# Gated spatial-mixing layer followed by sliding-window attention layer with sinks

A Trainium2 kernel in Tile, and a series of changes to it. Each change is traced through the code, then its result is given.

The kernel splits the fp32 operands of its large projections into a rounded part and a residue, and `mm3` forms these products from three matmuls each into one PSUM bank. The first layer (`v_layer`, `uz_layer`, `out_layer`) forms its big products from seven block products, whose operand sums are built in `sch` and similar tiles and whose results are combined after each group of steps. The second layer projects queries, keys and gates, runs `Unit` objects for windowed softmax with a sink, and projects back in `out_b0` and `out_b1`. Loads and stores run mostly on the Sync queue, splits on Scalar and Vector, small sums on Vector and GpSimd. Tiles share slots by tag, and waits are generated from the traced reads and writes of each tile.

## The inputs

The reference program's inputs, by name, type and shape:

~~~text
x: float32 [1, 1024, 1024]
a_w_in: float32 [1, 1024, 6144]
a_ln_g: float32 [1, 2048]
a_ln_b: float32 [1, 2048]
a_w_s: float32 [1, 8, 128, 128]
a_b_s: float32 [1, 8, 128]
a_w_out: float32 [1, 2048, 1024]
a_pre_g: float32 [1, 1024]
a_post_g: float32 [1, 1024]
kv_norm_g: float32 [1024]
w_k: float32 [1024, 256]
w_v: float32 [1024, 256]
b_w_in: float32 [1, 1024, 2048]
b_sinks: float32 [1, 16]
b_w_out: float32 [1, 1024, 1024]
b_pre_g: float32 [1, 1024]
b_post_g: float32 [1, 1024]
~~~

## The kernel

This version passes the check below. Parts that the changes do not touch are left out, as marked.

~~~python
from contextlib import ExitStack
import concourse.bass as bass
import concourse.tile as tile
from concourse import mybir
from concourse._compat import with_exitstack
F32 = mybir.dt.float32
F32R = mybir.dt.float32r
BF16 = mybir.dt.bfloat16
U32 = mybir.dt.uint32
AF = mybir.ActivationFunctionType
ALU = mybir.AluOpType
P = 128
D = 1024
S = 1024
TH = 512
NH = S // TH
KT = D // P
AW = 2048
CT = AW // P
G = 8
NB = S // P
EPS = 1e-6
G_PRE, G_LNG, G_LNB, G_KV, G_BPRE = 0, 8, 24, 40, 48
N_GAIN = 56
C_ID, C_BIAS, C_MERGE, C_PREV, C_QS = 0, 128, 640, 768, 896
N_CONST = 898
def step(*gens):
    for g in gens:
        next(g, None)
def chain(*gens):
    for g in gens:
        yield from g
def drain(g):
    for _ in g:
        pass
# ... lines 36 to 55 left out
):
    nc = tc.nc
    PS = bass.MemoryType.PSUM
    big = ctx.enter_context(tc.tile_pool(name="big", bufs=1))
    const = ctx.enter_context(tc.tile_pool(name="const", bufs=1))
    wpool = ctx.enter_context(tc.tile_pool(name="wpool", bufs=2))
    st = ctx.enter_context(tc.tile_pool(name="st", bufs=2))
    psum = ctx.enter_context(tc.tile_pool(name="psum", bufs=4, space=PS))
    dram = ctx.enter_context(tc.tile_pool(name="dram", bufs=1, space=bass.MemoryType.DRAM))
    def bank(tag, name):
        return psum.tile([P, 512], F32, tag=tag, name=name)
    h1d = [[dram.tile([P, D], F32, name=f"h1d{h}_{t}") for t in range(4)] for h in range(NH)]
    gn = const.tile([P, N_GAIN], F32, name="gn")
    nc.scalar.dma_start(out=gn, in_=gains)
    ident = const.tile([P, P], F32, name="ident")
    ones = const.tile([P, P], F32, name="ones")
    nc.vector.memset(ones, 1.0)
    small = const.tile([P, 5], F32, name="small")
# ... lines 74 to 76 left out
    def raw_tile(name):
        return wpool.tile([P, 1024], F32, tag="raw", name=f"raw_{name}", bufs=3)
    def wload(src, name):
        raw = raw_tile(name)
        nc.sync.dma_start(out=raw, in_=src)
        return raw
    def split(hi, lo, src):
        nc.scalar.activation(hi, src, AF.Copy)
        nc.vector.tensor_tensor(lo, src, hi.bitcast(F32), ALU.subtract)
    def split_scaled(hi, lo, src, g):
        nc.scalar.activation(hi, src, AF.Copy, scale=g)
        nc.vector.scalar_tensor_tensor(lo, src, g, hi.bitcast(F32), ALU.mult, ALU.subtract)
    class Weights:
        def __init__(self):
            self.order = []
            q, z = ([(wqz[i, m], "q") for m in range(8)] for i in range(2))
            kv = [(wkv[kp], f"kv{kp}") for kp in range(4)]
            self.order += q + kv + z + kv + q + z
            self.order += [(wo_b[gd, cp], "") for gd in range(2) for cp in range(4)]
            self.raw, self.done, self.at = [], [], 0
        def load(self, i):
            while len(self.raw) <= min(i, len(self.order) - 1):
                n = len(self.raw)
                src, kind = self.order[n]
                self.raw.append(wload(src, f"w{n}"))
        def split(self, i):
            while len(self.done) <= min(i, len(self.order) - 1):
                n = len(self.done)
                self.load(n)
                raw, kind = self.raw[n], self.order[n][1]
                hi = wpool.tile([P, 1024], F32R, tag="whi", name=f"whi{n}")
                lo = wpool.tile([P, 1024], F32R, tag="wlo", name=f"wlo{n}")
                halves = [slice(kk * 512, kk * 512 + 512) for kk in range(2)]
                if kind == "q":
                    rv = raw.rearrange("p (k c) -> p k c", k=KT)
                    g = gn[:, G_BPRE:G_BPRE + KT].unsqueeze(2).broadcast_to([P, KT, P])
                    nc.gpsimd.tensor_tensor(rv, rv, g, ALU.mult)
                if kind[:2] == "kv":
                    for kk, cs in enumerate(halves):
                        split_scaled(hi[:, cs], lo[:, cs], raw[:, cs], gain(G_KV, 2 * int(kind[2:]) + kk))
                else:
                    split(hi, lo, raw)
                self.done.append((hi, lo))
        def get(self):
            self.split(self.at)
            self.at += 1
            return self.done[self.at - 1]
        def ahead(self):
            self.split(self.at)
            self.load(self.at + 1)
    def gain(c, k):
        return gn[:, c + k:c + k + 1]
    weights = Weights()
    def wnext():
        w = weights.get()
        weights.ahead()
        return w
    def mm3(out, a_hi, a_lo, b_hi, b_lo, start, stop):
        nc.tensor.matmul(out, lhsT=a_hi, rhs=b_hi, start=start, stop=False, skip_group_check=True)
        nc.tensor.matmul(out, lhsT=a_hi, rhs=b_lo, start=False, stop=False, skip_group_check=True)
        nc.tensor.matmul(out, lhsT=a_lo, rhs=b_hi, start=False, stop=stop, skip_group_check=True)
    def pair(tag, name):
        return (big.tile([P, KT, TH], F32R, tag=tag + "a", name=name + "_hi"),
                big.tile([P, KT, TH], F32R, tag=tag + "b", name=name + "_lo"))
    def rstd(dst, ss, name, n=4):
        nc.vector.tensor_scalar(dst, ss, 1.0 / D, EPS, ALU.mult, ALU.add)
        nc.gpsimd.tensor_tensor(dst, dst, nhalf[:, :n], ALU.pow)
    def sumsq(acc, src, name):
        j = st.tile([P, src.shape[-1]], BF16, tag="junk", name=f"junk_{name}", bufs=1)
        nc.scalar.activation(j, src, AF.Square, accum_out=acc)
    def load_tok(src, name):
        t = st.tile([P, D], F32, tag="xt", name=name)
        nc.sync.dma_start(out=t, in_=src)
        return t
    def xrow(h, t):
        return x[h * TH + t * P:h * TH + (t + 1) * P, :]
    HT = KT // 2
    def add(out, a, b, op, eng=None):
        (eng or nc.vector).tensor_tensor(out, a, b, op)
    def copy(out, a):
        nc.scalar.activation(out, a, AF.Copy)
    def xrow(h, t):
        return x[h * TH + t * P:h * TH + (t + 1) * P, :]
    class Ring:
        def __init__(self, *places):
            self.places, self.at = places, 0
        def take(self, name):
            self.at += 1
            return self.places[(self.at - 1) % len(self.places)](name)
    def raw_of(pool, tag, bufs):
        return lambda name: pool.tile([P, 1024], F32, tag=tag, name=f"{tag}_{name}", bufs=bufs)
    def pair_of(pool, t, bufs):
        return lambda name: [pool.tile([P, 1024], F32R, tag=t + e, name=f"{t}{e}_{name}", bufs=bufs)
                             for e in ("hi", "lo")]
    def split_piece(ring, src, name):
        hi, lo = (t[:, 0:src.shape[-1]] for t in ring.take(name))
        split(hi, lo, src)
        return hi, lo
    def load(t, src):
        nc.sync.dma_start(out=t, in_=src)
        return t
    def sum_tile(name):
        return st.tile([P, 1024], F32, tag="xt", name=name)
    SLOT = {1: "P2a", 2: "P2b", 6: "P0a", 5: "P0b", 7: "P3a", 4: "P3b"}
    T = {}
    def t_alloc(m):
        if m in SLOT:
            t = big.tile([P, 2, HT, TH], F32R, tag=SLOT[m], name=f"T{m}")
            T[m] = (t[:, 0], t[:, 1])
        else:
            T[m] = tuple(big.tile([P, HT, TH], F32R, tag=f"P1_{i}", name=f"T{m}_{i}") for i in range(2))
    rx = [const.tile([P, 4], F32, name=f"rx{h}") for h in range(NH)]
    r1 = [const.tile([P, 4], F32, name=f"r1_{h}") for h in range(NH)]
    mv = const.tile([P, NB, 2], F32, name="mv")
    ve = const.tile([P, NB], F32, name="ve")
    vd = dram.tile([NB, P, AW], F32, name="vd")
    td = {m: dram.tile([8, P, TH], F32, name=f"td{m}") for m in range(1, 8)}
    def x_stats(h, raws):
        ss = const.tile([P, 4], F32, name=f"ssx{h}")
        for t in range(4):
            xs = load(raws.take(f"xs{h}_{t}"), xrow(h, t))
            sumsq(ss[:, t:t + 1], xs, f"x{h}_{t}")
            if t < 3:
                yield
        rstd(rx[h], ss, f"x{h}")
        yield
    bc = const.tile([P, NH, TH], F32, tag="gpost", name="bc")
    def broadcast_rstd():
        for h in range(NH):
            dg = sum_tile(f"dg{h}")[:, 0:512].rearrange("p (a b) -> p a b", a=4)
            for j in range(4):
                nc.vector.tensor_scalar(dg[:, j], ident, rx[h][:, j:j + 1], None, ALU.mult)
            ps = bank("s", f"bc{h}")
            nc.tensor.matmul(ps, lhsT=ones, rhs=dg.rearrange("p a b -> p (a b)"), start=True, stop=True)
            copy(bc[:, h], ps)
    uv_ctx = ExitStack()
    uv = uv_ctx.enter_context(tc.tile_pool(name="uv", bufs=1, reuse_waits="tile"))
    def shared(i, shape, dtype, name):
        return uv.tile(shape, dtype, tag=f"shared{i}", name=name)
    def v_layer(ahead):
        vp_ctx = ExitStack()
        vp = vp_ctx.enter_context(tc.tile_pool(name="vp", bufs=1, reuse_waits="tile"))
# ... lines 219 to 221 left out
        xa = big.tile([P, 2, HT, TH], F32, tag="P3b", name="xa")
        xb = big.tile([P, HT, TH], F32, tag="P1_1", name="xb")
        tch = big.tile([P, HT, TH], F32, tag="P1_0", name="tch")
        sch = None
        def xload(dst, l, j, k0, n):
            src = xT[(l * HT + k0) * P:(l * HT + k0 + n) * P, j * TH:(j + 1) * TH]
            nc.sync.dma_start(out=dst[:, k0:k0 + n], in_=src.rearrange("(k p) t -> p k t", p=P))
        def g(l, k):
            return gain(G_PRE, l * HT + k)
        def x22(u, name):
            r = raws.take(name).rearrange("p (k t) -> p k t", k=2)
            src = xT[(HT + 2 * u) * P:(HT + 2 * u + 2) * P, TH:2 * TH]
            nc.sync.dma_start(out=r, in_=src.rearrange("(k p) t -> p k t", p=P))
            return r
        def t_split(m, u, src):
            ks = slice(2 * u, 2 * u + 2)
            split(T[m][0][:, ks], T[m][1][:, ks], src)
        def t_prep(m, u):
            if u == 0:
                t_alloc(m)
            ks = (2 * u, 2 * u + 1)
            if m in (1, 2):
                l = m - 1
                src = xa[:, 0] if m == 1 else xb
                for k in ks:
                    split_scaled(T[m][0][:, k], T[m][1][:, k], src[:, k], g(l, k))
            elif m == 5:
                for k in ks:
                    nc.scalar.activation(xa[:, 0, k], xa[:, 0, k], AF.Copy, scale=g(0, k))
                    nc.vector.scalar_tensor_tensor(tch[:, k], xa[:, 1, k], g(0, k), xa[:, 0, k],
                                                   ALU.mult, ALU.subtract)
                t_split(m, u, tch[:, ks[0]:ks[0] + 2])
            elif m == 6:
                r = x22(u, f"x22a{u}")
                for i, k in enumerate(ks):
                    nc.vector.scalar_tensor_tensor(tch[:, k], r[:, i], g(1, k), tch[:, k], ALU.mult, ALU.subtract)
                t_split(m, u, tch[:, ks[0]:ks[0] + 2])
            elif m == 7:
                t = xa[:, 0, ks[0]:ks[0] + 2]
                add(t, tch[:, ks[0]:ks[0] + 2], t, ALU.subtract)
                t_split(m, u, t)
            elif m == 4:
                for k in ks:
                    nc.vector.scalar_tensor_tensor(tch[:, k], xb[:, k], g(1, k), tch[:, k], ALU.mult, ALU.subtract)
                t_split(m, u, tch[:, ks[0]:ks[0] + 2])
            else:
                r = x22(u, f"x22c{u}")
                for i, k in enumerate(ks):
                    split_scaled(T[m][0][:, k], T[m][1][:, k], r[:, i], g(1, k))
        def s_prep(Q, m, u):
            def raw(i, n):
                return load(raws.take(f"{Q}{m}{u}_{i}{n}"), wv_in[2 * Q + i, n])
            name = f"{Q}{m}{u}"
            if m in (1, 2, 4):
                return split_piece(pieces, raw(m // 4, u + 2 * (m > 1)), name)
            s = sch[:, 2 * u:2 * u + 2].rearrange("p a b -> p (a b)")
            if m == 5:
                add(s, raw(1, u), raw(1, 2 + u), ALU.add)
            elif m == 6:
                add(s, s, raw(0, u), ALU.subtract)
            elif m == 7:
                s3 = raw(1, 2 + u)
                add(s3, s3, s, ALU.subtract)
                s = s3
            else:
                add(s, raw(0, 2 + u), s, ALU.subtract)
            return split_piece(pieces, s, name)
        stats = vp.tile([P, NB, 4, 6], F32, name="bst")
        def emit(slot_, i, j, t, Q):
            qd = 2 * Q + i
            nc.vector.bn_stats(stats[:, 4 * j + t, qd], slot_)
            nc.scalar.dma_start(out=vd[4 * j + t, :, qd * 512:(qd + 1) * 512], in_=slot_)
        def done(out, src, i, j, t, Q):
            nc.scalar.activation(out, src, AF.Gelu_apprx_tanh, scale=rx[j][:, t:t + 1])
            emit(out, i, j, t, Q)
        ORDER = (1, 2, 5, 6, 7, 4, 3)
        steps = [(Q, m, u) for Q in range(2) for m in ORDER for u in range(2)]
        ready = {}
        def prep(n):
            nonlocal sch
            if n >= len(steps):
                return
            Q, m, u = steps[n]
            if (m, u) == (5, 0):
                sch = big.tile([P, HT, TH], F32, tag="P1_2", name=f"sch{Q}")
            if Q == 0:
                t_prep(m, u)
            ready[n] = s_prep(Q, m, u)
        t_alloc(1)
        xload(xa[:, 0], 0, 0, 0, 1)
        r0 = raws.take("v0")
        load(r0[:, 0:512], wv_in[0, 0][:, 0:512])
        xload(xa[:, 0], 0, 0, 1, 1)
        load(r0[:, 512:1024], wv_in[0, 0][:, 512:1024])
        xload(xa[:, 0], 0, 0, 2, 2)
        p0 = pieces.take("v0")
        for k in range(2):
            cs = slice(k * 512, k * 512 + 512)
            split_scaled(T[1][0][:, k], T[1][1][:, k], xa[:, 0, k], g(0, k))
            split(p0[0][:, cs], p0[1][:, cs], r0[:, cs])
        ready[0] = p0
        r1_ = load(raws.take("v1"), wv_in[0, 1])
        for k in range(2, 4):
            split_scaled(T[1][0][:, k], T[1][1][:, k], xa[:, 0, k], g(0, k))
        ready[1] = split_piece(pieces, r1_, "v1")
        xload(xb, 1, 0, 0, 2)
        prep(2)
        xload(xb, 1, 0, 2, 2)
        side = chain(x_stats(0, raws), x_stats(1, raws))
        bank_b = bank_c = None
        ahead = iter(ahead)
        a1, e6, e67 = [], None, []
        for n, (Q, m, u) in enumerate(steps):
            if u == 0:
# ... lines 336 to 362 left out
            for t in range(4):
# ... lines 364 to 370 left out
                elif m == 6:
                    if t == 0:
                        e6 = big.tile([P, 4, TH], F32, tag="P1_3", name=f"ve6_{Q}")
# ... lines 374 to 399 left out
    def uz_layer():
        w = pair_of(wpool, "w", 2)
        def half_of(i):
            def take(name):
                t = shared(i, [P, 2, 1024], F32R, f"uzhilo{i}_{name}")
                return [t[:, 0], t[:, 1]]
            return take
        pieces = Ring(w, half_of(0), w, half_of(1))
        slots, taken = [], [0]
        def slot():
            taken[0] += 1
            return slots[(taken[0] - 1) % len(slots)]
        quads = [(g, zz) for g in range(G) for zz in range(2)]
        raws, ops, acc = {}, {}, {}
        def fetch(q):
            if q < len(quads):
                g, zz = quads[q]
                raws[q] = [wload(wuz_in[zz, 2 * g + i], f"uz{q}_{i}") for i in range(2)]
        def prep1(q):
            if q >= len(quads):
                return
            r0, r1 = raws[q]
            ops[q] = {}
            hi, lo = split_piece(pieces, r0, f"g1_{q}")
            for i, m in enumerate((1, 2)):
                ops[q][m] = (hi[:, i * 512:(i + 1) * 512], lo[:, i * 512:(i + 1) * 512])
        def prep2(q):
            if q >= len(quads):
                return
            r0, r1 = raws[q]
            a11, a12, a21, a22 = (r[:, i * 512:(i + 1) * 512] for r in (r0, r1) for i in range(2))
            f, f2 = sum_tile(f"f{q}"), sum_tile(f"f2_{q}")
            s2, s1 = f[:, 0:512], f[:, 512:1024]
            s3, s4 = f2[:, 0:512], f2[:, 512:1024]
            eng = nc.gpsimd if q else nc.vector
            add(s1, a21, a22, ALU.add, eng)
            add(s2, s1, a11, ALU.subtract, eng)
            hi, lo = split_piece(pieces, f, f"g2_{q}")
            for i, m in enumerate((6, 5)):
                ops[q][m] = (hi[:, i * 512:(i + 1) * 512], lo[:, i * 512:(i + 1) * 512])
            add(s3, a11, a21, ALU.subtract, eng)
            add(s4, a12, s2, ALU.subtract, eng)
            raws[q] = (f2, a22)
        def prep3(q):
            if q >= len(quads):
                return
            f2, a22 = raws.pop(q)
            hi, lo = split_piece(pieces, f2, f"g3_{q}")
            for i, m in enumerate((7, 3)):
                ops[q][m] = (hi[:, i * 512:(i + 1) * 512], lo[:, i * 512:(i + 1) * 512])
            ops[q][4] = split_piece(pieces, a22, f"g4_{q}")
        def product(q, m, ps, first):
            hi, lo = ops[q][m]
            for k in range(HT):
                cs = slice(k * P, (k + 1) * P)
                mm3(ps, hi[:, cs], lo[:, cs], T[m][0][:, k], T[m][1][:, k], first and k == 0, k == HT - 1)
        def scale(s, j):
            add(s, s, bc[:, j], ALU.mult)
        grp = {}
        def group_consts(g):
            d = grp[g] = {}
            d["vg"] = vg = big.tile([P, NB, 256], F32, tag="P1_2", name=f"vg{g}")
            nc.sync.dma_start(out=vg, in_=vd[:, :, g * 256:(g + 1) * 256].rearrange("n p c -> p n c"))
            d["wc"] = wc = up.tile([P, P], F32, tag="wc", name=f"wc{g}", bufs=2)
            nc.sync.dma_start(out=wc, in_=ws_t[:, g])
            bsb = up.tile([P, P], F32, tag="bsb", name=f"bsb{g}", bufs=1)
# ... lines 466 to 470 left out
            for i in range(2):
                t1 = up.tile([P, P], F32, tag=f"t1{i}", name=f"t1_{g}{i}", bufs=1)
                nc.vector.scalar_tensor_tensor(t1, ps, gain(G_LNB, 2 * g + i), bsb, ALU.mult, ALU.add)
                d["t1"].append(t1)
        def normalise(g):
            vg = grp[g]["vg"]
            for n in range(NB):
                nc.vector.tensor_scalar(vg[:, n], vg[:, n], mv[:, n, 0:1], ve[:, n:n + 1], ALU.subtract, ALU.mult)
# ... lines 479 to 489 left out
        def finish(g, i, j):
            z = grp[g][1][i, j]
            nc.scalar.activation(z, z, AF.Silu)
            add(z, z, grp[g][0][i, j], ALU.mult)
            m = {(0, 0): 1, (1, 0): 2, (1, 1): 3}.get((i, j))
            if m:
                nc.sync.dma_start(out=td[m][g], in_=z)
        def sums(g):
            z = grp[g][1]
            for m, d, a, b in ((5, (0, 1), (0, 1), (0, 0)), (6, (1, 1), (1, 1), (0, 1)),
                               (7, (0, 0), (1, 1), (0, 0)), (4, (1, 0), (1, 0), (1, 1))):
                add(z[d], z[a], z[b], ALU.subtract, nc.gpsimd)
                nc.sync.dma_start(out=td[m][g], in_=z[d])
        def second(q, c):
            a = bank("s", f"ua{q}")
            product(q, 2, a, True)
            add(c[0, 0], c[0, 0], a, ALU.add)
            scale(c[0, 0], 0)
# ... lines 508 to 514 left out
        up = up_ctx.enter_context(tc.tile_pool(name="up", bufs=1, reuse_waits="tile"))
        more = up.tile([P, 6, TH], F32, name="uz_slots")
        four = big.tile([P, 4, TH], F32, tag="P1_3", name="uz_slots4")
# ... lines 518 to 589 left out
    def post_gain(src, name):
        g = const.tile([P, D], F32, tag="gpost", name=name)
        nc.sync.dma_start(out=g, in_=src.partition_broadcast(P))
        return g
    def yo_alloc(tags, name):
        t = [big.tile([P, 2, D], F32, tag=f"P1_{i}", name=f"{name}_{i}") for i in tags]
        return [t[i // 2][:, i % 2] for i in range(4)]
    def load_tok(src, name):
        t = st.tile([P, D], F32, tag="xt", name=name)
        nc.sync.dma_start(out=t, in_=src)
        return t
    def evac_out(yo, ss, ps, t, gd, gp, name):
        cs = slice(gd * 512, gd * 512 + 512)
        sumsq(ss[:, gd, t:t + 1], ps, f"{name}_{gd}_{t}")
        nc.vector.tensor_tensor(yo[:, cs], ps, gp[:, cs], ALU.mult)
    def chain_a(h, yo, ss, xs=None):
        r = const.tile([P, 4], F32, tag="rpa", name=f"rpa{h}")
        nc.vector.tensor_tensor(r, ss[:, 0], ss[:, 1], ALU.add)
        rstd(r, r, f"pa{h}")
        s1 = const.tile([P, 4], F32, tag="s1", name=f"s1_{h}")
        for t in range(4):
            xt = xs[t] if xs else load_tok(xrow(h, t), f"xa{h}_{t}")
            nc.vector.scalar_tensor_tensor(yo[t], yo[t], r[:, t:t + 1], xt, ALU.mult, ALU.add)
            nc.sync.dma_start(out=h1d[h][t], in_=yo[t])
            sumsq(s1[:, t:t + 1], yo[t], f"h1{h}_{t}")
            yield
        rstd(r1[h], s1, f"h1{h}")
        yield
    def norm_h1(h, n, yo=None):
        for t in range(4):
            if yo is None:
                xt = load_tok(h1d[h][t], f"hb{h}_{t}")
                src = xt
            else:
                xt = st.tile([P, D], F32, tag="xt", name=f"hb{h}_{t}")
                src = yo[t]
            nc.vector.tensor_scalar(xt, src, r1[h][:, t:t + 1], None, ALU.mult)
            yield
            for kq in range(2):
                ps = bank("s", f"nt{h}_{t}_{kq}").rearrange("p (k t) -> p k t", k=4)
                for k in range(4):
                    c = (kq * 4 + k) * P
                    nc.tensor.transpose(ps[:, k], xt[:, c:c + P], ident)
                sl = (slice(None), slice(kq * 4, kq * 4 + 4), slice(t * P, (t + 1) * P))
                split(n[0][sl], n[1][sl], ps)
            yield
    def out_layer():
        op_ctx = ExitStack()
        op = op_ctx.enter_context(tc.tile_pool(name="op", bufs=1, reuse_waits="tile"))
        gp = post_gain(a_post, "gpa")
        sch = op.tile([P, 8, TH], F32, name="scho")
        hl = [big.tile([P, 4, 1024], F32R, tag=t, name=f"ohilo{t}") for t in ("P0a", "P0b")]
        more = [big.tile([P, 4, 1024], F32, tag=t, name=f"oraw{t}") for t in ("P2a", "P2b")]
        w, raw = pair_of(wpool, "w", 2), raw_of(wpool, "raw", 3)
        def at(t, i, n):
            return lambda name: [t[:, j] for j in range(i, i + n)] if n > 1 else t[:, i]
        t_raws = Ring(*[at(more[0], i, 1) for i in range(4)])
        own = [at(more[1], i, 1) for i in range(4)]
        s_raws = Ring(*(([raw] * 3 + own) * 3 + own + [raw] * 3 + own))
        t_pieces = Ring(at(hl[0], 0, 2), at(hl[0], 2, 2), at(hl[1], 0, 2))
        s_pieces = Ring(w, at(hl[1], 2, 2), w)
        tmps = Ring(raw_of(op, "tmp", 2))
        def t_prep(m, u):
            t = t_raws.take(f"t{m}{u}")
            load(t.rearrange("p (a b) -> p a b", a=2), td[m][2 * u:2 * u + 2].rearrange("a p b -> p a b"))
            return split_piece(t_pieces, t, f"t{m}{u}")
        def fetch(dst, u, i, l):
            src = wo_a[i, 2 * u:2 * u + 2, :, l * 512:(l + 1) * 512]
            return load(dst.rearrange("p (c d) -> p c d", c=2), src.rearrange("c p d -> p c d"))
        def s_view(u):
            return sch[:, 2 * u:2 * u + 2].rearrange("p a b -> p (a b)")
        def s_prep(m, u):
            i, l = {1: (0, 0), 2: (0, 1), 3: (0, 1), 5: (0, 0), 6: (0, 0)}.get(m, (1, 1))
            r = s_raws.take(f"o{m}{u}")
            fetch(r, u, i, l)
            s = s_view(u)
            if m == 6:
                add(s, s, r, ALU.subtract)
            elif m == 7:
                d = tmps.take(f"o{m}{u}")
                add(d, r, s, ALU.subtract)
                s = d
            elif m == 5:
                d = tmps.take(f"o{m}{u}")
                add(d, s, r, ALU.add)
                s = d
            elif m == 3:
                add(s, r, s, ALU.subtract)
            else:
                s = r
            if m == 2:
                a22 = s_raws.take(f"o1_{u}")
                fetch(a22, u, 1, 1)
                add(s_view(u), s_view(u), a22, ALU.add)
            return split_piece(s_pieces, s, f"s{m}{u}")
        steps = [(m, u) for m in (1, 2, 6, 7, 4, 5, 3) for u in range(4)]
        ready = {}
        def prep(n):
            if n < len(steps):
                ready[n] = (t_prep(*steps[n]), s_prep(*steps[n]))
        yo = [None, None]
        ss = [const.tile([P, 2, 4], F32, name=f"ssa{h}") for h in range(2)]
        side = iter(())
        half = [slice(0, 512), slice(512, 1024)]
        def done(t, i, j, dst):
            sumsq(ss[j][:, i, t:t + 1], dst, f"oa{i}{j}_{t}")
            add(dst, dst, gp[:, half[i]], ALU.mult)
        prep(0)
        prep(1)
        for u in range(4):
            fetch(s_view(u), u, 1, 0)
        for n, (m, u) in enumerate(steps):
            if (m, u) == (4, 0):
                xs = [load(op.tile([P, D], F32, tag="xo", name=f"xo{t}", bufs=2) if t > 1 else
                           st.tile([P, D], F32, tag="xt", name=f"xo{t}"), xrow(0, t)) for t in range(4)]
            if u == 0:
                if m == 1:
                    bank_b = [bank("s", f"ob_{t}") for t in range(4)]
                elif m in (2, 5):
                    bank_c = [bank("mm", f"oc{m}_{t}") for t in range(4)]
            ps = bank_b if m in (1, 6, 7, 4) else bank_c
            (thi, tlo), (shi, slo) = ready.pop(n)
            for kk in range(2):
                cs = slice(kk * 512, kk * 512 + 512)
                k = 2 * u + kk
                for t in range(4):
                    ts_ = slice(kk * 512 + t * P, kk * 512 + (t + 1) * P)
                    mm3(ps[t], thi[:, ts_], tlo[:, ts_], shi[:, cs], slo[:, cs],
                        m in (1, 2, 5) and k == 0, k == 7)
                step(side)
            if u < 3:
                prep(n + 2)
                continue
            for t in range(4):
                if m == 1:
# ... lines 725 to 737 left out
                elif m == 4:
                    evac_out(yo[0][t], ss[0], ps[t], t, 1, gp, "oa10")
                elif m == 5:
                    dst = yo[1][t][:, half[1]]
                    add(dst, dst, ps[t], ALU.add)
                    done(t, 1, 1, dst)
                else:
                    dst = yo[1][t][:, half[0]]
                    add(dst, dst, ps[t], ALU.add)
                    done(t, 0, 1, dst)
            prep(n + 2)
            if m == 4:
                n0 = pair("P3", "n0")
                side = chain(chain_a(0, yo[0], ss[0], xs), iter(range(2)), norm_h1(0, n0, yo[0]))
        drain(side)
        op_ctx.close()
        return n0, yo[1], ss[1]
    warm = bank("s", "warm")
    for _ in range(8):
        nc.tensor.matmul(warm[:, 0:P], lhsT=ones, rhs=ones, start=True, stop=True)
    nc.scalar.dma_start(out=ident, in_=consts[:, C_ID:C_ID + P])
    uz = uz_layer()
    v_layer(uz)
    drain(uz)
    uv_ctx.close()
    n0, yo, ss = out_layer()
    bp = ctx.enter_context(tc.tile_pool(name="bp", bufs=1))
    bias = bp.tile([P, 4, P], F32, name="bias")
    nc.sync.dma_start(out=bias.rearrange("p a b -> p (a b)"), in_=consts[:, C_BIAS:C_BIAS + 512])
    mrg = bp.tile([P, P], F32, name="mrg")
    nc.sync.dma_start(out=mrg, in_=consts[:, C_MERGE:C_MERGE + P])
    mprev = bp.tile([P, P], F32, name="mprev")
    nc.sync.dma_start(out=mprev, in_=consts[:, C_PREV:C_PREV + P])
    neg = bp.tile([P, P], F32, name="neg")
    nc.vector.memset(neg, -1e30)
    kh = [bp.tile([P, 2, S], F32R, name=f"kh{i}") for i in range(2)]
    kl = bp.tile([P, 2, S], F32R, name="kl")
    qsc = bp.tile([P, 2], F32, name="qsc")
    nc.sync.dma_start(out=qsc, in_=consts[:, C_QS:C_QS + 2])
    snk = bp.tile([P, 4, 4], F32, name="snk")
    nc.sync.dma_start(out=snk.rearrange("p a b -> p (a b)"), in_=sinks.partition_broadcast(P))
    half = [slice(0, 64), slice(64, P)]
    vt = big.tile([P, NB, 256], F32, tag="P1_1", name="vt")
    def qz_tile(h, which, m, n):
        hi, lo = wnext()
        ps = bank("mm", f"qz{h}_{which}_{m}")
        for k in range(KT):
            cs = slice(k * P, (k + 1) * P)
            mm3(ps, hi[:, cs], lo[:, cs], n[0][:, k], n[1][:, k], k == 0, k == KT - 1)
            if k % 2 == 1 and k < KT - 1:
                yield
        return ps
    def q_phase(h, n, q):
        for m in range(8):
            ps = yield from qz_tile(h, 0, m, n)
            for par in range(2):
                rw, ot = half[par], half[1 - par]
                g = qsc[rw, m // 4:m // 4 + 1]
                nc.scalar.activation(q[par][rw, m], ps[rw], AF.Copy, scale=g)
                nc.vector.scalar_tensor_tensor(q[par][ot, m], ps[rw], g, q[par][rw, m].bitcast(F32),
                                               ALU.mult, ALU.subtract)
            yield
    def z_phase(h, n, z, m0, m1):
        for m in range(m0, m1):
            ps = yield from qz_tile(h, 1, m, n)
            zt = z[m // 4]
            nc.scalar.activation(zt[:, m % 4], ps, AF.Copy)
            if m % 2 == 1:
                zs = zt[:, m % 4 - 1:m % 4 + 1]
                nc.scalar.activation(zs, zs, AF.Silu)
            yield
# ... lines 809 to 835 left out
    class Unit:
        def __init__(self, b, p, gp, q, z):
            self.b, self.p, self.gp, self.q, self.z = b, p, gp, q, z
            self.id = f"{b}_{p}_{gp}"
        def scores(self):
# ... lines 841 to 843 left out
            pr = bp.tile([P, 4, P + 1], F32, tag="pr", name=f"pr{self.id}", bufs=2)
            mx = bp.tile([P, 2, 2], F32, tag="mx", name=f"mx{self.id}", bufs=2)
# ... lines 846 to 856 left out
            for g in range(2):
                m = p * 4 + gp * 2 + g
                for par in range(2):
                    rw = half[par]
                    nc.tensor.matmul(pss[par][:, g, w0:256], lhsT=q[par][rw, m, bs_], rhs=kl[rw, p, ks],
                                     start=False, stop=g == 1, skip_group_check=True)
            for par in range(2):
                ps = pss[par]
                c = ps[:, :, P:256]
                nc.vector.copy_predicated(c, mrg.bitcast(U32).unsqueeze(1).broadcast_to([P, 2, P]),
                                          ps[:, :, 0:P] if b > 0 else neg.unsqueeze(1).broadcast_to([P, 2, P]))
                kv = 2 * p + par
                for g in range(2):
                    gg = 2 * gp + g
                    nc.vector.tensor_tensor_reduce(pr[:, 2 * par + g, 0:P], c[:, g], bias[:, gg], 4.0 ** -kv,
                                                   snk[:, kv, gg:gg + 1], ALU.add, ALU.max, mx[:, par, g:g + 1])
            nm = bp.tile([P, 2, 2], F32, tag="nm", name=f"nm{self.id}", bufs=2)
            dn = bp.tile([P, 2, 2], F32, tag="dn", name=f"dn{self.id}", bufs=2)
            nc.vector.tensor_scalar(nm, mx, -1.0, None, ALU.mult)
            for i in range(4):
                nc.scalar.activation(pr[:, i], pr[:, i], AF.Exp, bias=nm[:, i // 2, i % 2:i % 2 + 1],
                                     accum_out=dn[:, i // 2, i % 2:i % 2 + 1])
            self.pr, self.dn = pr, dn
        def normalise(self):
            dn, pv = self.dn, self.pr[:, :, 0:P]
            nc.vector.reciprocal(dn, dn)
            nc.vector.tensor_tensor(pv, pv, dn.rearrange("p a b -> p (a b)").unsqueeze(2).broadcast_to([P, 4, P]),
                                    ALU.mult)
        def transposes(self):
            pt = bank("s", f"pt{self.id}")
            for i in range(4):
                nc.tensor.transpose(pt[:, i * P:(i + 1) * P], self.pr[:, i, 0:P], ident)
            ptv = pt.rearrange("p (a b) -> p a b", a=4)
            self.pc = pc = bp.tile([P, 4, P], F32, tag="pc", name=f"pc{self.id}")
            nc.scalar.activation(pc, ptv, AF.Copy)
            nc.gpsimd.affine_select(pc, pc, [[0, 4], [1, P]], ALU.is_ge, 0.0, base=0, channel_multiplier=-1)
            if self.b > 0:
                self.pp = bp.tile([P, 4, P], F32, tag="pp", name=f"pp{self.id}")
                nc.vector.tensor_tensor(self.pp, ptv, mprev.unsqueeze(1).broadcast_to([P, 4, P]), ALU.mult)
        def values(self):
            b, p, gp, q, z = self.b, self.p, self.gp, self.q, self.z
            bs_ = slice((b % 4) * P, (b % 4 + 1) * P)
            o = bank("s", f"o{self.id}")
            for par in range(2):
                kv = 2 * p + par
                rw = slice(par * 64, par * 64 + 64)
                gs = slice(2 * par, 2 * par + 2)
                vs = slice(kv * 64, kv * 64 + 64)
                nc.tensor.matmul(o[rw, 0:256], lhsT=vt[:, b, vs],
                                 rhs=self.pc[:, gs].rearrange("p a b -> p (a b)"), start=True, stop=b == 0)
                if b > 0:
                    nc.tensor.matmul(o[rw, 0:256], lhsT=vt[:, b - 1, vs],
                                     rhs=self.pp[:, gs].rearrange("p a b -> p (a b)"), start=False, stop=True)
            ms = slice(p * 4 + gp * 2, p * 4 + gp * 2 + 2)
            yt = bp.tile([P, 2, P], F32, tag="pp", name=f"yt{self.id}")
            nc.vector.tensor_tensor(yt, o[:, 0:256].rearrange("p (a b) -> p a b", a=2),
                                    z[p][:, gp * 2:gp * 2 + 2, bs_], ALU.mult)
            split(q[0][:, ms, bs_], q[1][:, ms, bs_], yt)
    def attn(h, q, z, fill, total, late=0):
        taken = [0, 0]
        n = 30 if late else 36
        def more():
            taken[0] += 1
            while taken[1] < min(total, total * taken[0] / n) + late * max(0, taken[0] - n):
                taken[1] += 1
                step(fill)
        units = [Unit(b, p, gp, q, z) for p in range(2) for gp in range(2) for b in range(4 * h, 4 * h + 4)]
        for i in range(len(units) + 2):
            if i < len(units):
# ... lines 926 to 934 left out
    def out_b0(y, yo, gp):
        ss = const.tile([P, 2, 4], F32, tag="ss", name="ssb0")
        for gd in range(2):
            ps = [bank("mm", f"ob0_{gd}_{t}") for t in range(4)]
            for cp in range(4):
                hi, lo = wnext()
                for j in range(2):
                    m = 2 * cp + j
                    cs = slice(j * 512, j * 512 + 512)
                    for t in range(4):
                        ts_ = slice(t * P, (t + 1) * P)
                        mm3(ps[t], y[0][:, m, ts_], y[1][:, m, ts_], hi[:, cs], lo[:, cs], m == 0, m == 7)
                        if t == 1:
                            yield
                    yield
            for t in range(4):
                evac_out(yo[t], ss, ps[t], t, gd, gp, "ob0")
        return ss
    def final(h, t, yo, ss):
        er = const.tile([P, 2], F32, tag="ef", name=f"ef{h}_{t}", bufs=2)
        e, r = er[:, 0:1], er[:, 1:2]
        nc.vector.tensor_scalar(e, ss[:, 0, t:t + 1], 1.0 / D, EPS, ALU.mult, ALU.add)
        nc.vector.tensor_scalar(r, ss[:, 1, t:t + 1], 1.0 / D, e, ALU.mult, ALU.add)
        nc.gpsimd.tensor_tensor(r, r, nhalf[:, 0:1], ALU.pow)
        xt = load_tok(h1d[h][t], f"hf{h}_{t}")
        for i in range(2):
            cs = slice(i * 512, i * 512 + 512)
            nc.vector.scalar_tensor_tensor(yo[:, cs], yo[:, cs], r, xt[:, cs], ALU.mult, ALU.add)
            if (h, t) == (1, 3) or i == 1:
                cs = cs if (h, t) == (1, 3) else slice(0, D)
                nc.sync.dma_start(out=out[h * TH + t * P:h * TH + (t + 1) * P, cs], in_=yo[:, cs])
    def out_b1(y, yo, gp, ss0, yo0):
        ss = const.tile([P, 2, 4], F32, tag="ss", name="ssb1")
        for gd in range(2):
            w = pair("P2" if gd == 0 else "P0", f"wob{gd}")
            wv = [a.rearrange("p (c j) d -> p c j d", j=2) for a in w]
            for cp in range(4):
                raw = wload(wo_b[gd, cp], f"ob1_{gd}_{cp}").rearrange("p (j d) -> p j d", j=2)
                split(wv[0][:, cp], wv[1][:, cp], raw)
            for t in range(4):
                ps = bank("mm", f"ob1_{gd}_{t}")
                ts_ = slice(t * P, (t + 1) * P)
                for m in range(8):
                    mm3(ps, y[0][:, m, ts_], y[1][:, m, ts_], w[0][:, m], w[1][:, m], m == 0, m == 7)
                    if m % 2 == 1 and m < 7:
                        yield
                evac_out(yo[t], ss, ps, t, gd, gp, "ob1")
                if gd == 0:
                    final(0, t, yo0[t], ss0)
                else:
                    final(1, t, yo[t], ss)
                yield
    side = chain_a(1, yo, ss)
    q0 = pair("P0", "q0")
    main = q_phase(0, n0, q0)
# ... lines 990 to 992 left out
    drain(side)
    gp = post_gain(b_post, "gpb")
    drain(kv_phase(0, n0))
    n1 = pair("P2", "n1")
    z0, z1 = ([big.tile([P, 4, TH], F32, tag=f"P1_{2 * i}", name=f"z{h}_{i}") for i in range(2)]
# ... lines 998 to 1006 left out
    def tail():
        yo = yo_alloc((3, 0), "yb0")
        ss = yield from out_b0(q0, yo, gp)
        yield from out_b1(q1, yo_alloc((1, 2), "yb1"), gp, ss, yo)
# ... lines 1011 to 1013 left out
def _layouts(i):
    import numpy as np
    def c(a):
        return np.ascontiguousarray(a)
# ... lines 1018 to 1026 left out
    kv = np.concatenate([i["w_k"], i["w_v"]], axis=1)
    kv = kv.reshape(4, 2, P, 512).transpose(0, 2, 1, 3).reshape(4, P, 1024)
    qz = i["b_w_in"][0].reshape(8, P, 2, 2, 2, 4, 64).transpose(2, 3, 5, 1, 0, 4, 6).reshape(2, 8, P, 1024)
    wob = i["b_w_out"][0].reshape(2, 2, 4, 64, D).transpose(0, 2, 1, 3, 4)
    wob = wob.reshape(4, 2, P, 2, 512).transpose(3, 0, 2, 1, 4).reshape(2, 4, P, 1024)
    r = np.arange(P)[:, None]
    j = np.arange(P)[None, :]
    dist = np.where(j <= r, r - j, r - j + P).astype(f)
    slopes = np.array([2.0 ** (-8.0 * (h + 1) / 16) for h in range(4)], f)
    cst = np.zeros((P, N_CONST), f)
    cst[:, C_ID:C_ID + P] = np.eye(P, dtype=f)
    cst[:, C_BIAS:C_BIAS + 512] = (-slopes[None, :, None] * dist[:, None, :]).reshape(P, 512)
    cst[:, C_MERGE:C_MERGE + P] = (j > r).astype(f)
    cst[:, C_PREV:C_PREV + P] = (r > j).astype(f)
    for p in range(2):
        cst[0:64, C_QS + p] = 0.125 * 4.0 ** (2 * p)
        cst[64:P, C_QS + p] = 0.125 * 4.0 ** (2 * p + 1)
    return {
        "x": c(i["x"][0]), "xT": c(i["x"][0].T), "wv_in": c(v), "wuz_in": c(uz), "wo_a": c(wo),
        "gains": c(gains), "a_post": c(i["a_post_g"][0]), "b_post": c(i["b_post_g"][0]),
        "ws_t": c(wst), "bs": c(i["a_b_s"][0].reshape(-1)), "wkv": c(kv), "wqz": c(qz), "wo_b": c(wob),
        "sinks": c(i["b_sinks"][0]), "consts": cst,
    }
def kernel(**inputs):
# ... lines 1051 to 1057 left out
    for name, a in _layouts({k: _np.asarray(v) for k, v in inputs.items()}).items():
        arrays[f"in_{name}_dram"] = a
        args.append(nc.dram_tensor(f"in_{name}_dram", a.shape, _mybir.dt.from_np(a.dtype), kind="ExternalInput").ap())
    args.append(nc.dram_tensor("out_0_dram", (S, D), F32, kind="ExternalOutput").ap())
# ... lines 1062 to 1066 left out
~~~

## The check

Each version is built for the chip and then run in the instruction-level simulator with its race detector on. The run must end, and the outputs must be finite and agree with the reference within bounds. A version can fail by a data race (a PSUM bank conflict among them), a semaphore race, a deadlock, NaN or inf, wrong values, a read of memory that it has not written, or a refusal by the build. The simulator fills memory that was never written with NaN and refuses most reads of bytes that still belong to an earlier tile. Tile gives a tile its slot at its first write; tiles of one tag take their slots in the order in which the code first writes them, while other ready work may be reordered; a deadlock over slots is found when the kernel is built.

## Change 1, to the kernel above

~~~diff
--- before.py
+++ after.py
@@ -431,14 +431,13 @@
             f, f2 = sum_tile(f"f{q}"), sum_tile(f"f2_{q}")
             s2, s1 = f[:, 0:512], f[:, 512:1024]
             s3, s4 = f2[:, 0:512], f2[:, 512:1024]
-            eng = nc.gpsimd if q else nc.vector
-            add(s1, a21, a22, ALU.add, eng)
-            add(s2, s1, a11, ALU.subtract, eng)
+            add(s1, a21, a22, ALU.add, nc.gpsimd)
+            add(s2, s1, a11, ALU.subtract, nc.gpsimd)
             hi, lo = split_piece(pieces, f, f"g2_{q}")
             for i, m in enumerate((6, 5)):
                 ops[q][m] = (hi[:, i * 512:(i + 1) * 512], lo[:, i * 512:(i + 1) * 512])
-            add(s3, a11, a21, ALU.subtract, eng)
-            add(s4, a12, s2, ALU.subtract, eng)
+            add(s3, a11, a21, ALU.subtract, nc.gpsimd)
+            add(s4, a12, s2, ALU.subtract, nc.gpsimd)
             raws[q] = (f2, a22)
         def prep3(q):
             if q >= len(quads):
@@ -644,8 +643,7 @@
         def at(t, i, n):
             return lambda name: [t[:, j] for j in range(i, i + n)] if n > 1 else t[:, i]
         t_raws = Ring(*[at(more[0], i, 1) for i in range(4)])
-        own = [at(more[1], i, 1) for i in range(4)]
-        s_raws = Ring(*(([raw] * 3 + own) * 3 + own + [raw] * 3 + own))
+        s_raws = Ring(raw, raw, raw, *[at(more[1], i, 1) for i in range(4)])
         t_pieces = Ring(at(hl[0], 0, 2), at(hl[0], 2, 2), at(hl[1], 0, 2))
         s_pieces = Ring(w, at(hl[1], 2, 2), w)
         tmps = Ring(raw_of(op, "tmp", 2))
@@ -664,10 +662,10 @@
             fetch(r, u, i, l)
             s = s_view(u)
             if m == 6:
-                add(s, s, r, ALU.subtract)
+                add(s, s, r, ALU.subtract, nc.gpsimd)
             elif m == 7:
                 d = tmps.take(f"o{m}{u}")
-                add(d, r, s, ALU.subtract)
+                add(d, r, s, ALU.subtract, nc.gpsimd)
                 s = d
             elif m == 5:
                 d = tmps.take(f"o{m}{u}")
@@ -680,7 +678,7 @@
             if m == 2:
                 a22 = s_raws.take(f"o1_{u}")
                 fetch(a22, u, 1, 1)
-                add(s_view(u), s_view(u), a22, ALU.add)
+                add(s_view(u), s_view(u), a22, ALU.add, nc.gpsimd)
             return split_piece(s_pieces, s, f"s{m}{u}")
         steps = [(m, u) for m in (1, 2, 6, 7, 4, 5, 3) for u in range(4)]
         ready = {}
@@ -717,8 +715,8 @@
                     mm3(ps[t], thi[:, ts_], tlo[:, ts_], shi[:, cs], slo[:, cs],
                         m in (1, 2, 5) and k == 0, k == 7)
                 step(side)
+            prep(n + 2)
             if u < 3:
-                prep(n + 2)
                 continue
             for t in range(4):
                 if m == 1:
@@ -745,7 +743,6 @@
                     dst = yo[1][t][:, half[0]]
                     add(dst, dst, ps[t], ALU.add)
                     done(t, 0, 1, dst)
-            prep(n + 2)
             if m == 4:
                 n0 = pair("P3", "n0")
                 side = chain(chain_a(0, yo[0], ss[0], xs), iter(range(2)), norm_h1(0, n0, yo[0]))
~~~

The change moves several subtractions and additions of `prep2` and `s_prep` to `nc.gpsimd`, shortens the `s_raws` ring to seven places, and runs every `prep(n + 2)` before the evacuation of `ps`. Two things are to be checked: whether each place in `s_raws` is read for the last time before it is refilled, and whether `prep(n + 2)` needs nothing that the evacuation after it must first release.

`s_prep` takes a place with `r = s_raws.take(f"o{m}{u}")`, fills it by `fetch`, and reads it for the last time in the same call, in an `add` or in the closing `split_piece`. For m == 2 a second place, `a22`, is taken before `r` is split; it is the next of seven, so the two differ. Every refill is therefore traced after the last read of the old contents, and the fetch waits for that read. The moved `add` calls touch SBUF tiles only; the Trainium skill ("PSUM — Partial Sum Buffer") bars GpSimd from PSUM.

`prep(n + 2)` takes no PSUM bank. `t_pieces` and `s_pieces` come round every three takes, and of the two `w` slots the one due is also that of step n - 1. The `mm3` calls of step n - 1 are already traced, and when u is 3 they belong to the same m, so they do not wait for the evacuation of `ps`. `prep(0)`, `prep(1)` and one `prep(n + 2)` per trip prepare each of the 28 steps once.

Verdict: it passes the check.

Result: the version passed the check.

## Change 2, on top of change 1

~~~diff
--- before.py
+++ after.py
@@ -317,8 +317,11 @@
         p0 = pieces.take("v0")
         for k in range(2):
             cs = slice(k * 512, k * 512 + 512)
-            split_scaled(T[1][0][:, k], T[1][1][:, k], xa[:, 0, k], g(0, k))
-            split(p0[0][:, cs], p0[1][:, cs], r0[:, cs])
+            nc.scalar.activation(T[1][0][:, k], xa[:, 0, k], AF.Copy, scale=g(0, k))
+            nc.vector.tensor_copy(p0[0][:, cs], r0[:, cs])
+            nc.vector.scalar_tensor_tensor(T[1][1][:, k], xa[:, 0, k], g(0, k), T[1][0][:, k].bitcast(F32),
+                                           ALU.mult, ALU.subtract)
+            nc.vector.tensor_tensor(p0[1][:, cs], r0[:, cs], p0[0][:, cs].bitcast(F32), ALU.subtract)
         ready[0] = p0
         r1_ = load(raws.take("v1"), wv_in[0, 1])
         for k in range(2, 4):
@@ -750,7 +753,7 @@
         op_ctx.close()
         return n0, yo[1], ss[1]
     warm = bank("s", "warm")
-    for _ in range(8):
+    for _ in range(11):
         nc.tensor.matmul(warm[:, 0:P], lhsT=ones, rhs=ones, start=True, stop=True)
     nc.scalar.dma_start(out=ident, in_=consts[:, C_ID:C_ID + P])
     uz = uz_layer()
@@ -947,19 +950,23 @@
             for t in range(4):
                 evac_out(yo[t], ss, ps[t], t, gd, gp, "ob0")
         return ss
-    def final(h, t, yo, ss):
+    def final_rstd(h, t, ss):
         er = const.tile([P, 2], F32, tag="ef", name=f"ef{h}_{t}", bufs=2)
         e, r = er[:, 0:1], er[:, 1:2]
         nc.vector.tensor_scalar(e, ss[:, 0, t:t + 1], 1.0 / D, EPS, ALU.mult, ALU.add)
         nc.vector.tensor_scalar(r, ss[:, 1, t:t + 1], 1.0 / D, e, ALU.mult, ALU.add)
         nc.gpsimd.tensor_tensor(r, r, nhalf[:, 0:1], ALU.pow)
+        return r
+    def final(h, t, yo, ss, r=None):
+        r = final_rstd(h, t, ss) if r is None else r
         xt = load_tok(h1d[h][t], f"hf{h}_{t}")
         for i in range(2):
             cs = slice(i * 512, i * 512 + 512)
             nc.vector.scalar_tensor_tensor(yo[:, cs], yo[:, cs], r, xt[:, cs], ALU.mult, ALU.add)
             if (h, t) == (1, 3) or i == 1:
                 cs = cs if (h, t) == (1, 3) else slice(0, D)
-                nc.sync.dma_start(out=out[h * TH + t * P:h * TH + (t + 1) * P, cs], in_=yo[:, cs])
+                (nc.scalar if (h, t, i) == (1, 3, 1) else nc.sync).dma_start(
+                    out=out[h * TH + t * P:h * TH + (t + 1) * P, cs], in_=yo[:, cs])
     def out_b1(y, yo, gp, ss0, yo0):
         ss = const.tile([P, 2, 4], F32, tag="ss", name="ssb1")
         for gd in range(2):
@@ -975,11 +982,17 @@
                     mm3(ps, y[0][:, m, ts_], y[1][:, m, ts_], w[0][:, m], w[1][:, m], m == 0, m == 7)
                     if m % 2 == 1 and m < 7:
                         yield
-                evac_out(yo[t], ss, ps, t, gd, gp, "ob1")
+                r = None
+                if (gd, t) == (1, 3):
+                    sumsq(ss[:, gd, t:t + 1], ps, "ob1_last")
+                    r = final_rstd(1, t, ss)
+                    nc.vector.tensor_tensor(yo[t][:, 512:1024], ps, gp[:, 512:1024], ALU.mult)
+                else:
+                    evac_out(yo[t], ss, ps, t, gd, gp, "ob1")
                 if gd == 0:
                     final(0, t, yo0[t], ss0)
                 else:
-                    final(1, t, yo[t], ss)
+                    final(1, t, yo[t], ss, r)
                 yield
     side = chain_a(1, yo, ss)
     q0 = pair("P0", "q0")
~~~

The change interleaves the first splits of `v_layer` and rounds `p0` with a Vector copy, adds three warm-up matmuls, computes the last `final_rstd` earlier, and stores the last half row from the Scalar queue. Two things are to be checked: whether `tensor_copy` leaves in `p0[0]` the rounded values that `p0[1]` completes, and whether `final_rstd(1, t, ss)` runs after both its sums in `ss` are written.

For k = 0 and 1, `nc.vector.tensor_copy(p0[0][:, cs], r0[:, cs])` writes columns 0:512 and then 512:1024. The last line of the loop reads the same slice through `bitcast(F32)` and writes `r0` minus it to `p0[1]`. Both run on Vector; the Trainium skill ("VectorE: DVE Perf Modes") says program order alone does not make such a read safe, and the traced dependency supplies the wait. The residue is taken from what is stored, so the two parts add up to `r0`, as in `split`, up to the rounding of the residue itself. `T[1]` receives the two instructions of `split_scaled`, in that order.

`final_rstd(1, t, ss)` reads `ss[:, 0, 3]` and `ss[:, 1, 3]`. `evac_out` wrote the first during the gd == 0 pass, and `sumsq(ss[:, gd, t:t + 1], ps, "ob1_last")` writes the second on the line above the call. `final` then uses this `r`, after the product into `yo[t][:, 512:1024]`. The Scalar store covers columns 512:1024 and the Sync store 0:512. The three added matmuls only overwrite `warm` with `start=True`.

Verdict: it passes the check.

Result: the version passed the check.

## Change 3, on top of change 1

This one passes the check and is taken as given; a later change starts from it.

~~~diff
--- before.py
+++ after.py
@@ -763,8 +763,6 @@
     nc.sync.dma_start(out=bias.rearrange("p a b -> p (a b)"), in_=consts[:, C_BIAS:C_BIAS + 512])
     mrg = bp.tile([P, P], F32, name="mrg")
     nc.sync.dma_start(out=mrg, in_=consts[:, C_MERGE:C_MERGE + P])
-    mprev = bp.tile([P, P], F32, name="mprev")
-    nc.sync.dma_start(out=mprev, in_=consts[:, C_PREV:C_PREV + P])
     neg = bp.tile([P, P], F32, name="neg")
     nc.vector.memset(neg, -1e30)
     kh = [bp.tile([P, 2, S], F32R, name=f"kh{i}") for i in range(2)]
@@ -773,6 +771,7 @@
     nc.sync.dma_start(out=qsc, in_=consts[:, C_QS:C_QS + 2])
     snk = bp.tile([P, 4, 4], F32, name="snk")
     nc.sync.dma_start(out=snk.rearrange("p a b -> p (a b)"), in_=sinks.partition_broadcast(P))
+    nc.vector.tensor_scalar(snk, snk, -1.0, None, ALU.mult)
     half = [slice(0, 64), slice(64, P)]
     vt = big.tile([P, NB, 256], F32, tag="P1_1", name="vt")
     def qz_tile(h, which, m, n):
@@ -865,13 +864,11 @@
                 kv = 2 * p + par
                 for g in range(2):
                     gg = 2 * gp + g
-                    nc.vector.tensor_tensor_reduce(pr[:, 2 * par + g, 0:P], c[:, g], bias[:, gg], 4.0 ** -kv,
-                                                   snk[:, kv, gg:gg + 1], ALU.add, ALU.max, mx[:, par, g:g + 1])
-            nm = bp.tile([P, 2, 2], F32, tag="nm", name=f"nm{self.id}", bufs=2)
+                    nc.vector.tensor_tensor_reduce(pr[:, 2 * par + g, 0:P], c[:, g], bias[:, gg], -(4.0 ** -kv),
+                                                   snk[:, kv, gg:gg + 1], ALU.add, ALU.min, mx[:, par, g:g + 1])
             dn = bp.tile([P, 2, 2], F32, tag="dn", name=f"dn{self.id}", bufs=2)
-            nc.vector.tensor_scalar(nm, mx, -1.0, None, ALU.mult)
             for i in range(4):
-                nc.scalar.activation(pr[:, i], pr[:, i], AF.Exp, bias=nm[:, i // 2, i % 2:i % 2 + 1],
+                nc.scalar.activation(pr[:, i], pr[:, i], AF.Exp, bias=mx[:, i // 2, i % 2:i % 2 + 1], scale=-1.0,
                                      accum_out=dn[:, i // 2, i % 2:i % 2 + 1])
             self.pr, self.dn = pr, dn
         def normalise(self):
@@ -886,10 +883,10 @@
             ptv = pt.rearrange("p (a b) -> p a b", a=4)
             self.pc = pc = bp.tile([P, 4, P], F32, tag="pc", name=f"pc{self.id}")
             nc.scalar.activation(pc, ptv, AF.Copy)
-            nc.gpsimd.affine_select(pc, pc, [[0, 4], [1, P]], ALU.is_ge, 0.0, base=0, channel_multiplier=-1)
             if self.b > 0:
                 self.pp = bp.tile([P, 4, P], F32, tag="pp", name=f"pp{self.id}")
-                nc.vector.tensor_tensor(self.pp, ptv, mprev.unsqueeze(1).broadcast_to([P, 4, P]), ALU.mult)
+                nc.gpsimd.affine_select(self.pp, pc, [[0, 4], [-1, P]], ALU.is_ge, 0.0, base=-1, channel_multiplier=1)
+            nc.gpsimd.affine_select(pc, pc, [[0, 4], [1, P]], ALU.is_ge, 0.0, base=0, channel_multiplier=-1)
         def values(self):
             b, p, gp, q, z = self.b, self.p, self.gp, self.q, self.z
             bs_ = slice((b % 4) * P, (b % 4 + 1) * P)
@@ -1034,7 +1031,6 @@
     cst[:, C_ID:C_ID + P] = np.eye(P, dtype=f)
     cst[:, C_BIAS:C_BIAS + 512] = (-slopes[None, :, None] * dist[:, None, :]).reshape(P, 512)
     cst[:, C_MERGE:C_MERGE + P] = (j > r).astype(f)
-    cst[:, C_PREV:C_PREV + P] = (r > j).astype(f)
     for p in range(2):
         cst[0:64, C_QS + p] = 0.125 * 4.0 ** (2 * p)
         cst[64:P, C_QS + p] = 0.125 * 4.0 ** (2 * p + 1)
~~~

## Change 4, to the kernel above

~~~diff
--- before.py
+++ after.py
@@ -645,10 +645,10 @@
             return lambda name: [t[:, j] for j in range(i, i + n)] if n > 1 else t[:, i]
         t_raws = Ring(*[at(more[0], i, 1) for i in range(4)])
         own = [at(more[1], i, 1) for i in range(4)]
-        s_raws = Ring(*(([raw] * 3 + own) * 3 + own + [raw] * 3 + own))
+        extra = raw_of(op, "tmp", 2)
+        s_raws = Ring(*(([raw] * 3 + own + [extra] * 2) * 2 + own + [raw] * 3 + [extra] * 2 + [raw] * 1 + own))
         t_pieces = Ring(at(hl[0], 0, 2), at(hl[0], 2, 2), at(hl[1], 0, 2))
-        s_pieces = Ring(w, at(hl[1], 2, 2), w)
-        tmps = Ring(raw_of(op, "tmp", 2))
+        s_pieces = Ring(at(hl[1], 2, 2), w, w)
         def t_prep(m, u):
             t = t_raws.take(f"t{m}{u}")
             load(t.rearrange("p (a b) -> p a b", a=2), td[m][2 * u:2 * u + 2].rearrange("a p b -> p a b"))
@@ -658,7 +658,8 @@
             return load(dst.rearrange("p (c d) -> p c d", c=2), src.rearrange("c p d -> p c d"))
         def s_view(u):
             return sch[:, 2 * u:2 * u + 2].rearrange("p a b -> p (a b)")
-        def s_prep(m, u):
+        summed = {}
+        def s_sum(m, u):
             i, l = {1: (0, 0), 2: (0, 1), 3: (0, 1), 5: (0, 0), 6: (0, 0)}.get(m, (1, 1))
             r = s_raws.take(f"o{m}{u}")
             fetch(r, u, i, l)
@@ -666,13 +667,11 @@
             if m == 6:
                 add(s, s, r, ALU.subtract)
             elif m == 7:
-                d = tmps.take(f"o{m}{u}")
-                add(d, r, s, ALU.subtract)
-                s = d
+                add(r, r, s, ALU.subtract)
+                s = r
             elif m == 5:
-                d = tmps.take(f"o{m}{u}")
-                add(d, s, r, ALU.add)
-                s = d
+                add(r, s, r, ALU.add)
+                s = r
             elif m == 3:
                 add(s, r, s, ALU.subtract)
             else:
@@ -681,12 +680,17 @@
                 a22 = s_raws.take(f"o1_{u}")
                 fetch(a22, u, 1, 1)
                 add(s_view(u), s_view(u), a22, ALU.add)
-            return split_piece(s_pieces, s, f"s{m}{u}")
+            summed[m, u] = s
+        def s_prep(m, u):
+            return split_piece(s_pieces, summed.pop((m, u)), f"s{m}{u}")
         steps = [(m, u) for m in (1, 2, 6, 7, 4, 5, 3) for u in range(4)]
         ready = {}
         def prep(n):
             if n < len(steps):
                 ready[n] = (t_prep(*steps[n]), s_prep(*steps[n]))
+            if n + LEAD < len(steps):
+                s_sum(*steps[n + LEAD])
+        LEAD = 3
         yo = [None, None]
         ss = [const.tile([P, 2, 4], F32, name=f"ssa{h}") for h in range(2)]
         side = iter(())
@@ -694,11 +698,16 @@
         def done(t, i, j, dst):
             sumsq(ss[j][:, i, t:t + 1], dst, f"oa{i}{j}_{t}")
             add(dst, dst, gp[:, half[i]], ALU.mult)
+        for n in range(2):
+            s_sum(*steps[n])
+        s_sum(*steps[2])
         prep(0)
-        prep(1)
         for u in range(4):
             fetch(s_view(u), u, 1, 0)
+        prep(1)
         for n, (m, u) in enumerate(steps):
+            if n == len(steps) - 2:
+                weights.load(2)
             if (m, u) == (4, 0):
                 xs = [load(op.tile([P, D], F32, tag="xo", name=f"xo{t}", bufs=2) if t > 1 else
                            st.tile([P, D], F32, tag="xt", name=f"xo{t}"), xrow(0, t)) for t in range(4)]
@@ -753,7 +762,7 @@
         op_ctx.close()
         return n0, yo[1], ss[1]
     warm = bank("s", "warm")
-    for _ in range(8):
+    for _ in range(11):
         nc.tensor.matmul(warm[:, 0:P], lhsT=ones, rhs=ones, start=True, stop=True)
     nc.scalar.dma_start(out=ident, in_=consts[:, C_ID:C_ID + P])
     uz = uz_layer()
@@ -950,19 +959,23 @@
             for t in range(4):
                 evac_out(yo[t], ss, ps[t], t, gd, gp, "ob0")
         return ss
-    def final(h, t, yo, ss):
+    def final_rstd(h, t, ss):
         er = const.tile([P, 2], F32, tag="ef", name=f"ef{h}_{t}", bufs=2)
         e, r = er[:, 0:1], er[:, 1:2]
         nc.vector.tensor_scalar(e, ss[:, 0, t:t + 1], 1.0 / D, EPS, ALU.mult, ALU.add)
         nc.vector.tensor_scalar(r, ss[:, 1, t:t + 1], 1.0 / D, e, ALU.mult, ALU.add)
         nc.gpsimd.tensor_tensor(r, r, nhalf[:, 0:1], ALU.pow)
+        return r
+    def final(h, t, yo, ss, r=None):
+        r = final_rstd(h, t, ss) if r is None else r
         xt = load_tok(h1d[h][t], f"hf{h}_{t}")
         for i in range(2):
             cs = slice(i * 512, i * 512 + 512)
             nc.vector.scalar_tensor_tensor(yo[:, cs], yo[:, cs], r, xt[:, cs], ALU.mult, ALU.add)
             if (h, t) == (1, 3) or i == 1:
                 cs = cs if (h, t) == (1, 3) else slice(0, D)
-                nc.sync.dma_start(out=out[h * TH + t * P:h * TH + (t + 1) * P, cs], in_=yo[:, cs])
+                (nc.scalar if (h, t, i) == (1, 3, 1) else nc.sync).dma_start(
+                    out=out[h * TH + t * P:h * TH + (t + 1) * P, cs], in_=yo[:, cs])
     def out_b1(y, yo, gp, ss0, yo0):
         ss = const.tile([P, 2, 4], F32, tag="ss", name="ssb1")
         for gd in range(2):
@@ -978,11 +991,17 @@
                     mm3(ps, y[0][:, m, ts_], y[1][:, m, ts_], w[0][:, m], w[1][:, m], m == 0, m == 7)
                     if m % 2 == 1 and m < 7:
                         yield
-                evac_out(yo[t], ss, ps, t, gd, gp, "ob1")
+                r = None
+                if (gd, t) == (1, 3):
+                    sumsq(ss[:, gd, t:t + 1], ps, "ob1_last")
+                    r = final_rstd(1, t, ss)
+                    nc.vector.tensor_tensor(yo[t][:, 512:1024], ps, gp[:, 512:1024], ALU.mult)
+                else:
+                    evac_out(yo[t], ss, ps, t, gd, gp, "ob1")
                 if gd == 0:
                     final(0, t, yo0[t], ss0)
                 else:
-                    final(1, t, yo[t], ss)
+                    final(1, t, yo[t], ss, r)
                 yield
     side = chain_a(1, yo, ss)
     q0 = pair("P0", "q0")
~~~

The change separates `s_sum` from `s_prep` and runs it three steps ahead with a new `s_raws` order, loads three weights early, and reorders the end of the last output tile. Two things are to be checked: whether each `s_raws` place keeps its data until the later split has read it, and whether `s_sum` updates each `s_view(u)` after its fetch and after every reader of the old value.

`prep(n)` splits step n and then calls `s_sum(*steps[n + LEAD])` with LEAD = 3. The sum of step k is thus traced after the split of step k - 3, and a place is safe to refill three steps later. The ring has 32 places for 32 takes, two per u at m == 2. An `own` view returns after five steps or more (steps 3 and 8, then 14 and 24); the two `extra` slots after seven or more; the three `raw` slots after five or more (steps 2 and 7, 18 and 23). `weights.load(2)` comes at n = 26, after `prep(27)`, and takes the slots of steps 19, 20 and 23, all split.

`prep(0)` sums step 3, with m == 1, which leaves `sch` alone. The fetch loop follows, and step 4, the first to add into `s_view(u)`, is summed in `prep(1)` after it. For each u the sums come at steps 4 + u and 8 + u, reads at 12 + u and 20 + u, and the last overwrite at 24 + u. The m == 6 split is in `prep(8 + u)`, before that overwrite.

Verdict: it passes the check.

Result: the version passed the check.

## Change 5, on top of change 4

~~~diff
--- before.py
+++ after.py
@@ -123,7 +123,7 @@
             return self.done[self.at - 1]
         def ahead(self):
             self.split(self.at)
-            self.load(self.at + 1)
+            self.load(self.at + 2)
     def gain(c, k):
         return gn[:, c + k:c + k + 1]
     weights = Weights()
@@ -317,8 +317,11 @@
         p0 = pieces.take("v0")
         for k in range(2):
             cs = slice(k * 512, k * 512 + 512)
-            split_scaled(T[1][0][:, k], T[1][1][:, k], xa[:, 0, k], g(0, k))
-            split(p0[0][:, cs], p0[1][:, cs], r0[:, cs])
+            nc.scalar.activation(T[1][0][:, k], xa[:, 0, k], AF.Copy, scale=g(0, k))
+            nc.vector.tensor_copy(p0[0][:, cs], r0[:, cs])
+            nc.vector.scalar_tensor_tensor(T[1][1][:, k], xa[:, 0, k], g(0, k), T[1][0][:, k].bitcast(F32),
+                                           ALU.mult, ALU.subtract)
+            nc.vector.tensor_tensor(p0[1][:, cs], r0[:, cs], p0[0][:, cs].bitcast(F32), ALU.subtract)
         ready[0] = p0
         r1_ = load(raws.take("v1"), wv_in[0, 1])
         for k in range(2, 4):
@@ -991,17 +994,11 @@
                     mm3(ps, y[0][:, m, ts_], y[1][:, m, ts_], w[0][:, m], w[1][:, m], m == 0, m == 7)
                     if m % 2 == 1 and m < 7:
                         yield
-                r = None
-                if (gd, t) == (1, 3):
-                    sumsq(ss[:, gd, t:t + 1], ps, "ob1_last")
-                    r = final_rstd(1, t, ss)
-                    nc.vector.tensor_tensor(yo[t][:, 512:1024], ps, gp[:, 512:1024], ALU.mult)
-                else:
-                    evac_out(yo[t], ss, ps, t, gd, gp, "ob1")
+                evac_out(yo[t], ss, ps, t, gd, gp, "ob1")
                 if gd == 0:
                     final(0, t, yo0[t], ss0)
                 else:
-                    final(1, t, yo[t], ss, r)
+                    final(1, t, yo[t], ss)
                 yield
     side = chain_a(1, yo, ss)
     q0 = pair("P0", "q0")
~~~

The change loads weights one step further ahead, interleaves the first splits of `v_layer` with a Vector copy for `p0`, and returns the last output tile to `evac_out` followed by `final`. Two things are to be checked: whether `load(self.at + 2)` reuses one of the three `raw` slots only after its earlier tile's split is written, and whether `p0[1]` is computed from the rounded values that `tensor_copy` left in `p0[0]`.

`get` splits weight `self.at` and raises `self.at`; `ahead` then runs `self.split(self.at)` before `self.load(self.at + 2)`. The tag `raw` has three slots, so weight at + 2 takes the slot of weight at - 1, the one `get` has split. After `weights.load(2)` the first `wnext` splits weights 0 and 1, and weight 3 enters the slot of weight 0 behind that split's reads.

For k = 0 and 1, `nc.vector.tensor_copy(p0[0][:, cs], r0[:, cs])` fills columns 0:512 and then 512:1024. The closing `tensor_tensor` of each trip reads that slice through `bitcast(F32)` and writes `r0` minus it to `p0[1]`. The traced read after write puts a wait between them, and since the residue comes from the stored values, both parts together restore `r0` up to the residue's own rounding.

At the last tile `evac_out` runs `sumsq` into `ss[:, 1, 3]`, then the product into `yo`. `final(1, t, yo[t], ss)` follows with r as None, so it calls `final_rstd` after both sums are written.

Verdict: it passes the check.

Result: the version passed the check.

## Change 6, on top of change 3

~~~diff
--- before.py
+++ after.py
@@ -22,8 +22,8 @@
 EPS = 1e-6
 G_PRE, G_LNG, G_LNB, G_KV, G_BPRE = 0, 8, 24, 40, 48
 N_GAIN = 56
-C_ID, C_BIAS, C_MERGE, C_PREV, C_QS = 0, 128, 640, 768, 896
-N_CONST = 898
+C_ID, C_BIAS, C_MERGE, C_QS = 0, 128, 640, 768
+N_CONST = 770
 def step(*gens):
     for g in gens:
         next(g, None)
@@ -771,7 +771,6 @@
     nc.sync.dma_start(out=qsc, in_=consts[:, C_QS:C_QS + 2])
     snk = bp.tile([P, 4, 4], F32, name="snk")
     nc.sync.dma_start(out=snk.rearrange("p a b -> p (a b)"), in_=sinks.partition_broadcast(P))
-    nc.vector.tensor_scalar(snk, snk, -1.0, None, ALU.mult)
     half = [slice(0, 64), slice(64, P)]
     vt = big.tile([P, NB, 256], F32, tag="P1_1", name="vt")
     def qz_tile(h, which, m, n):
~~~

The change removes the unused `C_PREV` columns, moves `C_QS` to 768 with `N_CONST` at 770, and deletes the `tensor_scalar` on `snk` after its load. Two things are to be checked: whether `snk` holds the sinks with the sign that `ALU.min` and `scale=-1.0` require, and whether `_layouts` and the load of `qsc` agree on the columns of `consts`.

`snk` is filled by the DMA from `sinks.partition_broadcast(P)`, and the deleted `tensor_scalar` was the line that turned its sign. It now holds plus the sink. The reduction still scales by `-(4.0 ** -kv)`, so columns 0:P of `pr` are minus the scores, and `ALU.min` mixes them with plus the sink. A wrong shift in `mx` alone would cancel in the division by `dn`. The sink's column does not cancel: `pr[:, i]` has 129 columns under `scale=-1.0`, and in the version it starts from the last one needed the negated sink. The deleted line was the only printed one that turned that column, so it now gives exp(mx - sink) where the softmax needs exp(mx + sink). `accum_out` adds that to `dn`, and `normalise` divides every probability by it.

`_layouts` writes `cst[0:64, C_QS + p]` and `cst[64:P, C_QS + p]`, columns 768 and 769 of 770, and `qsc` loads `consts[:, C_QS:C_QS + 2]`, the same two. `C_MERGE` ends at 768, so that place holds. Every exponent is at most 0, so the outputs are finite, with wrong attention weights wherever the sink is not zero.

Verdict: it gives wrong values.

Result: the version gave wrong values.

~~~text
output 0 (1, 1024, 1024): relative error 7.521e-02 (under 2e-2 is asked for); farthest at (0, 0, 484): 2.2262110710144043 for 3.5399010181427
~~~
